# A change to a kernel

A Trainium2 kernel in raw Bass. Each change is traced through the code before it is run; then its result is given, and at the end why.

## The inputs

From the reference program:

~~~python
D_MODEL = 1024
BATCH = 1
SEQ = 512
DEPTH = 1
GRID_W = 64
HEAD_DIM = 64
ATTN_WIDTH = D_MODEL // 2
N_ATTN_HEADS = ATTN_WIDTH // HEAD_DIM
N_KV_HEADS = N_ATTN_HEADS // 4
KV_WIDTH = N_KV_HEADS * HEAD_DIM
SSM_WIDTH = D_MODEL // 2
SSM_HEAD_DIM = 64
SSM_HEADS = SSM_WIDTH // SSM_HEAD_DIM
SSM_GROUPS = 2
SSM_STATE = 128
SSM_CHUNK = 128
CONV_K = 5
XBC_WIDTH = SSM_WIDTH + 2 * SSM_GROUPS * SSM_STATE
D_MIX = ATTN_WIDTH + SSM_WIDTH
IN_SPLITS = (ATTN_WIDTH,
             ATTN_WIDTH + KV_WIDTH,
             ATTN_WIDTH + 2 * KV_WIDTH,
             ATTN_WIDTH + 2 * KV_WIDTH + SSM_WIDTH,
             ATTN_WIDTH + 2 * KV_WIDTH + SSM_WIDTH + XBC_WIDTH)
IN_WIDTH = IN_SPLITS[-1] + 2 * SSM_HEADS
Q_BLOCK = 128
ROPE_THETA = 10000.0
ROPE_AXIS_DIM = HEAD_DIM // 2
N_EXPERTS = 32
TOP_K = 4
D_EXPERT = D_MODEL
SWIGLU_LIMIT = 7.0
SWIGLU_ALPHA = 1.702
MOE_BLOCK = 128
EPS = 1e-6
kernel_name = "hymba_ssd_axial_gqa_moe_encoder"
_drawn_inputs = setup_inputs
def setup_inputs(seed: int = 0) -> dict:
    key = jax.random.key(seed)
    ks = jax.random.split(key, 24)
    f32 = jnp.float32
    nrm = lambda k, shape, s: jax.random.normal(k, shape, f32) * s
    gain = lambda k, shape: 1.0 + 0.02 * jax.random.normal(k, shape, f32)
    dt0 = jnp.exp(jax.random.uniform(ks[7], (DEPTH, 2, SSM_HEADS), f32) * (math.log(0.1) - math.log(0.001)) + math.log(0.001))
    return {
        "x": nrm(ks[0], (BATCH, SEQ, D_MODEL), 1.0),
        "norm_mix": gain(ks[1], (DEPTH, D_MODEL)),
        "w_in": nrm(ks[2], (DEPTH, D_MODEL, IN_WIDTH), D_MODEL ** -0.5),
        "q_norm": gain(ks[3], (DEPTH, HEAD_DIM)),
        "k_norm": gain(ks[4], (DEPTH, HEAD_DIM)),
        "conv_w": nrm(ks[5], (DEPTH, CONV_K, XBC_WIDTH), CONV_K ** -0.5),
        "conv_b": nrm(ks[6], (DEPTH, XBC_WIDTH), 0.02),
        "dt_bias": dt0 + jnp.log(-jnp.expm1(-dt0)),
        "a_log": jnp.log(jax.random.uniform(ks[8], (DEPTH, 2, SSM_HEADS), f32, 1.0, 16.0)),
        "d_skip": gain(ks[9], (DEPTH, SSM_HEADS)),
        "ssm_norm": gain(ks[10], (DEPTH, SSM_WIDTH)),
        "attn_norm": gain(ks[11], (DEPTH, ATTN_WIDTH)),
        "w_out": nrm(ks[12], (DEPTH, D_MIX, D_MODEL), D_MIX ** -0.5),
        "norm_ffn": gain(ks[13], (DEPTH, D_MODEL)),
        "w_router": nrm(ks[14], (DEPTH, D_MODEL, N_EXPERTS), D_MODEL ** -0.5),
        "b_router": nrm(ks[15], (DEPTH, N_EXPERTS), 0.01),
        "w_gate": nrm(ks[16], (DEPTH, N_EXPERTS, D_MODEL, D_EXPERT), D_MODEL ** -0.5),
        "b_gate": nrm(ks[17], (DEPTH, N_EXPERTS, D_EXPERT), 0.01),
        "w_up": nrm(ks[18], (DEPTH, N_EXPERTS, D_MODEL, D_EXPERT), D_MODEL ** -0.5),
        "b_up": nrm(ks[19], (DEPTH, N_EXPERTS, D_EXPERT), 0.01),
        "w_down": nrm(ks[20], (DEPTH, N_EXPERTS, D_EXPERT, D_MODEL), D_EXPERT ** -0.5),
        "b_down": nrm(ks[21], (DEPTH, N_EXPERTS, D_MODEL), 0.01),
    }
def setup_inputs(seed=0):
    import zlib
    import numpy as np
    out = dict(_drawn_inputs(seed))
    spreads = {}
    factors = {'d_skip': 13.317, 'b_router': 2.782, 'b_gate': 8.0, 'b_up': 24.381, 'b_down': 8.0}
    for name, (base, spread) in spreads.items():
        noise = np.random.default_rng([zlib.crc32(name.encode()), seed]).standard_normal(out[name].shape)
        drawn = base * np.exp(spread * noise) if base else spread * noise
        out[name] = __import__('jax').numpy.asarray(drawn.astype(out[name].dtype))
    for name, factor in factors.items():
        out[name] = (out[name] * factor).astype(out[name].dtype)
    return out
~~~

## The kernel

This version passes the check below. Parts that the changes do not touch are left out, as marked.

~~~python
import concourse.bass as bass
from concourse import mybir
from collections import namedtuple
from contextlib import ExitStack
import numpy as np
F32 = mybir.dt.float32
F32R = mybir.dt.float32r
I32 = mybir.dt.int32
U32 = mybir.dt.uint32
ALU = mybir.AluOpType
ACT = mybir.ActivationFunctionType
AX = mybir.AxisListType
P = 128
SEQ, DM = 512, 1024
NT = SEQ // P
KT = DM // P
HD = 64
NH, NKV = 8, 2
SH, SG, SN = 8, 2, 128
HPG = SH // SG
AW = NH * HD
KVW = NKV * HD
SW = SH * HD
GW = SW // SG
# ... lines 25 to 31 left out
NE, TOPK = 32, 4
# ... lines 33 to 36 left out
IW = 52
# ... lines 38 to 40 left out
SLOT = 4096
# ... lines 42 to 49 left out
FIXED = 2
# ... lines 51 to 71 left out
VISITS, AT = visits()
# ... lines 73 to 105 left out
            out += [(2, j - 1, r) for r in range(PIECES)]
    return out + [(2, NE - 1, r) for r in range(PIECES)]
TURNING = turning_uses()
# ... lines 109 to 115 stand in the diff
C_GM = C_REP + P
C_EPS = C_GM + MAX_GROUPS
C_ROW = C_EPS + 1
# ... lines 119 to 129 left out
def constants():
# ... lines 131 to 155 left out
    first = np.maximum(FIXED - row, 0) * f(1 << 15) - row
# ... lines 157 to 161 left out
def units():
# ... lines 163 to 165 left out
    u += ["q0", "kv0", "q1", "kv1"] + [f"cs{c}" for c in range(NT)] + ["tq0", "tk0"]
# ... lines 167 to 169 left out
    u += ["z1", "z2", "z3", "tq3", "tk3"]
    for c in range(NT):
        u += decay_units(c + 1) + [f"yd{c}"] + [f"sf{c}"] * (c < NT - 1) + [f"sb{c}"] * (c > 0)
# ... lines 173 to 202 stand in the diff
def hybrid_layer(nc, d, out, hn):
    ctx = ExitStack()
    with ctx:
        def sem(name):
            return ctx.enter_context(nc.semaphore(name))
        big = ctx.enter_context(nc.sbuf_tensor("ring", [P, 8 * SLOT], F32))
        ring, rows = big[:, 0:6 * SLOT], big[:, 6 * SLOT:8 * SLOT]
# ... lines 210 to 212 left out
        def take(n):
            at[0] += n
            assert at[0] <= REST, at[0]
            return rest[:, at[0] - n:at[0]]
        def cut(ap, *sizes):
            names = "abcd"[:len(sizes)]
            return ap.rearrange(f"p ({' '.join(names)}) -> p {' '.join(names)}", **dict(zip(names, sizes)))
        const = take(C_END)
        c_le, c_ge, c_gt, c_lt, ident, ones, iota = (const[:, n * P:(n + 1) * P] for n in range(7))
# ... lines 222 to 230 left out
        dtb, alog, dsk = take(2 * SH), take(2 * SH), take(SH)
# ... lines 232 to 235 left out
        pc_att, pc_ssm, pc_ffn = pcol[:, 56:60], pcol[:, 60:64], pcol[:, 64:72]
# ... lines 237 to 243 left out
        probs = [xsb_w[:, n * 512:n * 512 + 512] for n in range(4)]
# ... lines 245 to 252 left out
        posm = cut(vs_w[:, NT * NE * 2:NT * NE * 3], NT, NE)
# ... lines 254 to 258 left out
        xs = cut(xs_w, NT, SW)
# ... lines 260 to 262 left out
        xpad_w = take(2 * (SEQ + CONV - 1))
        xpad = cut(xpad_w, 2, SEQ + CONV - 1)
        ytmp = [xpad_w[:, n * 512:n * 512 + 512] for n in range(2)]
        QKW = (NH + NKV) * HD
        qk_w = take(3 * QKW + 2 * KVW)
        qk, qk2, qk3 = (qk_w[:, n * QKW:(n + 1) * QKW] for n in range(3))
# ... lines 269 to 275 stand in the diff
        mixsT = [cut(xc_w[:, n * 512:n * 512 + 512], SH // 2, P) for n in (4, 5)]
        ssq = take(NT); rstd = take(NT)
        dt_w = take(4 * NT * 16)
        dtr, dta, dtv, da = (cut(dt_w[:, n * NT * 16:(n + 1) * NT * 16], NT, 16) for n in range(4))
        ex = cut(take(NT * 48), NT, 48)
# ... lines 281 to 286 stand in the diff
        nmx = take(NT); ws = cut(take(NT * TOPK), NT, TOPK); wsum = take(NT); wrec = take(NT)
        items_f = cut(take(2 * IW), 2, IW)
        expert_i, over_i = take(NE), take(IW)
        over_n = take(1)
        idx_g = [take(1) for _ in range(2)]
        pay = [cut(take(NT * 2), NT, 2) for _ in range(2)]
        dmask = [cut(take(MAX_GROUPS * 2), MAX_GROUPS, 2) for _ in range(2)]
# ... lines 294 to 309 left out
        msk = cut(rt[:, 4, :], NT, NE)
# ... lines 311 to 316 left out
        x1 = cut(ring[:, SLOT:2 * SLOT], NT, DM)
# ... lines 318 to 320 left out
        ydsb = cut(ring[:, 2 * SLOT + 3072:2 * SLOT + 5120], NT, SW)
        w_out_s = cut(ring[:, 7 * 2048:9 * 2048], KT // 2, DM)
        ta = ring[:, 9 * 2048:10 * 2048]
        w_out_a = cut(ring[:, 10 * 2048:12 * 2048], KT // 2, DM)
        xn = cut(xc_w[:, 0:2 * DM], 2, DM)
        xd = [[w[:, n * 512:n * 512 + 512] for n in range(4)] for w in (ta, rows[:, 0:2048])]
        hrw = ta[:, 0:DM]
# ... lines 328 to 332 left out
        pair = [ctx.enter_context(nc.psum_tensor(f"pair{n}", [P, 1024], F32)) for n in range(4)]
        bank = [pair[n // 2][:, n % 2 * 512:n % 2 * 512 + 512] for n in range(8)]
# ... lines 335 to 340 left out
        def wait_full(eng, u):
            turn, b = where[u]
            eng.wait_ge(psum_full[b], turn + 1)
            return bank[b]
        def freed(ins, u):
            ins.then_inc(psum_free[where[u][1]], 1)
        def wait_taken(eng, u):
            turn, b = where[u]
            eng.wait_ge(psum_free[b], turn + 1)
# ... lines 350 to 352 left out
        s_woa, s_wos, s_wr, s_gffn = sem("w_out_attn_in"), sem("w_out_ssd_in"), sem("w_router_in"), sem("gain_ffn_in")
        s_xr = [sem(f"x{t}_again") for t in range(NT)]
        s_rstd, s_xn, s_pad0 = sem("rstd_ready"), sem("xn_ready"), sem("pads_zeroed")
        s_act, s_dve = sem("act_chain"), sem("dve_chain")
# ... lines 357 to 359 left out
        s_xdt, s_prev = sem("xdt_ready"), sem("prev_ready")
        s_qss, s_qrs, s_rot = sem("qk_copied"), sem("qk_rstd"), sem("qk_rotated")
        s_qsq = sem("qk_squares")
        s_zsig = sem("z_sigmoid")
        s_nb = sem("row_max")
        s_of, s_ofree = sem("attn_full"), sem("attn_taken")
# ... lines 366 to 372 stand in the diff
        s_wrg = sem("router_gained")
        s_key, s_prm, s_ovf = sem("keys_compared"), sem("order_columns"), sem("overflow_columns")
        s_tab, s_over, s_pay = sem("order_ready"), sem("overflow_ready"), sem("payload_ready")
# ... lines 376 to 392 left out
        hn_d = hn
# ... lines 394 to 396 left out
        def over(ap, k):
            return ap.unsqueeze(2).to_broadcast([P, ap.shape[1], k])
# ... lines 399 to 414 left out
        visit_at = [[visit(v) for v in vs_] for vs_ in AT]
# ... lines 416 to 490 left out
        def _(sp):
            def load(n, e):
                m, j, r = STREAM[n]
                turn, slot = at_piece[m, j, r]
                if turn:
                    piece_used(sp, n - NRING)
                sp.dma_start(pieces[slot], piece_source(m, e, r)).then_inc(s_raw[slot], 16)
            sp.dma_start(const, d["const"]).then_inc(s_const, 16)
            for t in range(NT):
                sp.dma_start(xsb[:, t, :], x_d[t]).then_inc(s_x[t], 16)
            for name, r0, n in (("norm_mix", 0, 8), ("conv_b", 8, 8), ("conv_w", 16, 40),
# ... lines 502 to 507 left out
                sp.dma_start(praw[r0:r0 + n, :], src).then_inc(s_par, 16)
            for n, (a, b) in enumerate(((XBC0, INW), (0, Z0), (Z0, XBC0))):
                sp.dma_start(w_in[:, :, a:b], w_in_d[:, :, a:b]).then_inc(s_win[n], 16)
                if n == 2:
                    sp.dma_start(w_out_a, w_out_d[:, 0:KT // 2, :]).then_inc(s_woa, 16)
                if n == 0:
                    for dst, src in ((dtb, d["dt_bias"][0].rearrange("a h -> (a h)")),
# ... lines 515 to 517 left out
                        sp.dma_start(dst, bc(src)).then_inc(s_rows, 16)
            wait_full(sp, f"z{NT - 1}")
            sp.dma_start(w_out_s, w_out_d[:, KT // 2:KT, :]).then_inc(s_wos, 16)
            for t in range(NT):
                sp.dma_start(x1[:, t, :], x_d[t]).then_inc(s_xr[t], 16)
            wait_full(sp, f"tk{NT - 1}")
            sp.dma_start(wr, d["w_router"][0].rearrange("(k p) n -> p k n", p=P)).then_inc(s_wr, 16)
            load(0, 0)
            load(1, 0)
            wait_full(sp, f"yd{NT - 1}")
            wait_full(sp, f"sb{NT - 1}")
            sp.dma_start(gffn, bc(d["norm_ffn"][0])).then_inc(s_gffn, 16)
            load(2, 0)
            load(3, 0)
            def store(t):
# ... lines 533 to 558 stand in the diff
            load(12, STREAM[12][1])
            store(NT - 1)
            for n in (13, 14):
                load(n, STREAM[n][1])
            sp.wait_ge(s_ost, 16 * NT)
            sp.wait_ge(s_hst, 16 * NT)
            wait_full(sp, f"lg{NT - 1}")
# ... lines 566 to 568 left out
            for n in range(NRING, len(STREAM)):
                m, j, r = STREAM[n]
                if j not in held:
                    if j == FIXED:
                        sp.wait_ge(s_tab, 1)
                    held[j] = position_expert(sp, j)
                load(n, held[j])
            sp.wait_ge(s_over, 1)
            def over_loads(q):
                sp.wait_ge(s_done, q + 1)
                e = over_expert(sp, q)
                for m in range(3):
                    src = d[BIASES[m]][0, e]
                    for k in range(NQ):
                        sp.dma_start(bias_x[k * TOK:(k + 1) * TOK, m * QW:(m + 1) * QW],
                                     bc(src[k * QW:(k + 1) * QW], TOK)).then_inc(s_bover, 16)
                for m in range(3):
                    for r in range(PIECES):
                        turn, slot = over_piece(q, m * PIECES + r)
                        sp.dma_start(pieces[slot], piece_source(m, e, r)).then_inc(s_raw[slot], 16)
# ... lines 589 to 594 stand in the diff
            for c in range(NT):
                for di, mask in enumerate((c_gt, c_lt)):
                    for g in range(SG):
# ... lines 598 to 601 left out
                            wait_full(pool, f"xT{NT - 1}b")
                        nc.gpsimd.tensor_tensor(
                            out=sm[k % 2], in0=times(mask, HPG),
# ... lines 605 to 623 stand in the diff
            nc.gpsimd.tensor_tensor(out=wr, in0=wr, in1=over(pc_ffn, NE), op=ALU.mult).then_inc(s_wrg, 1)
            wait_full(pool, f"yf{NT - 1}")
            wait_full(pool, f"os{NT - 1}b")
            nc.gpsimd.memset(xc_w[:, 2 * DM:4 * DM], 0.0).then_inc(s_zero, 1)
            pool.wait_ge(s_zero, 1)
            pool.wait_ge(s_of, NPAIR)
            p = nc.gpsimd
            p.tensor_copy(payload[:, :, :, 0], over(tok_c, NE)).then_inc(s_pay, 1)
            pool.wait_ge(s_hst, 16 * NT)
# ... lines 633 to 643 left out
            def scatter(vi):
# ... lines 645 to 648 left out
                for g in range(vi.G):
                    p.indirect_dma_start(
                        out=out_rows, out_offset=bass.IndirectOffsetOnAxis(ap=sidx[vi.ring][:, g:g + 1].bitcast(I32), axis=0),
                        in_=yrow_b[vi.b][:, g * QW:(g + 1) * QW], in_offset=None, bounds_check=SEQ * NQ - 1, oob_is_err=False,
                        compute_op=ALU.add).then_inc(s_scat, 16)
# ... lines 654 to 663 left out
            pool.wait_ge(s_ost, 16 * NT)
# ... lines 665 to 682 left out
        def _(act):
            chain = [0]
            def link(ins):
                chain[0] += 1
                ins.then_inc(s_act, 1)
                act.wait_ge(s_act, chain[0])
# ... lines 689 to 697 left out
            rms(rstd, ssq, DM).then_inc(s_rstd, 1)
# ... lines 699 to 723 left out
            def take_qkv(t):
# ... lines 725 to 732 left out
                nc.scalar.activation(qk2, qk, ACT.Square).then_inc(s_qsq, 1)
                act.wait_ge(s_qss, t + 2)
                rms(qrs, qss, HD).then_inc(s_qrs, 1)
# ... lines 736 to 773 left out
            for c in range(NT):
# ... lines 775 to 778 left out
                copy_out(f"yd{c}", ydsb[:, c, :])
            def weights(t):
                act.wait_ge(s_rt, t + 1)
# ... lines 782 to 794 stand in the diff
                        wait_full(act, f"p{s - 2}b")
                    for h in range(2):
                        ps = wait_full(act, f"s{s}{'ab'[h]}")
                        head = s % 4 * 2 + h
# ... lines 799 to 844 stand in the diff
                if back := before_turned(vi):
                    wait_unit(act, back.units[1])
                for h in range(2):
# ... lines 848 to 866 left out
            def weigh(vi):
                wait_unit_taken(act, vi.units[2])
                for g in range(vi.G):
                    y = yrow_b[vi.b][:, g * QW:(g + 1) * QW]
                    ins = nc.scalar.activation(y, y, ACT.Copy, scale=wv[vi.ring][:, g:g + 1])
                ins.then_inc(s_y, 1)
# ... lines 873 to 896 left out
        def _(dve):
            v = nc.vector
            chain = [0]
            def link(ins):
                chain[0] += 1
                ins.then_inc(s_dve, 1)
                dve.wait_ge(s_dve, chain[0])
            def tt(out, a, b, op=ALU.mult):
                return v.tensor_tensor(out=out, in0=a, in1=b, op=op)
            link(v.memset(xpad[:, :, 0:2], 0.0))
            v.memset(xpad[:, :, 2 + SEQ:4 + SEQ], 0.0).then_inc(s_pad0, 1)
            ps = wait_full(dve, "par")
            freed(v.tensor_copy(pcol, ps[:, 0:NPAR]), "par")
            wait_taken(dve, "par")
            for t in range(NT + 1):
                if t < NT:
# ... lines 913 to 915 left out
                    v.tensor_scalar(out=xn[:, t % 2, :], in0=xsb[:, t, :], scalar1=rstd[:, t:t + 1], scalar2=None,
                                    op0=ALU.mult).then_inc(s_xn, 1)
# ... lines 918 to 940 left out
            for n, ch in enumerate(CHANNELS):
# ... lines 942 to 945 left out
                for j in range(1, CONV):
                    ins = v.scalar_tensor_tensor(out=acc, in0=xpad[:, n % 2, j:j + SEQ],
# ... lines 948 to 957 left out
            def rotate(t):
                dve.wait_ge(s_qsq, t + 1)
                v.tensor_reduce(out=qss, in_=cut(qk2, 10, HD), axis=AX.X, op=ALU.add).then_inc(s_qss, 1)
# ... lines 961 to 966 left out
                for axis in range(2):
                    for x in range(2):
                        o = axis * 32 + x * 16
                        i_ = axis * 32 + (1 - x) * 16
                        ins = tt(cut(qk3, 10, HD)[:, :, o:o + 16], cut(qk, 10, HD)[:, :, i_:i_ + 16],
# ... lines 972 to 975 left out
                tt(qk3[:, 0:AW], qk3[:, 0:AW], qk2[:, 0:AW], ALU.add).then_inc(s_rot, 1)
            def by_head(ap):
                return cut(ap, SH, HD)
            seg = [0]
            def chunk(c):
# ... lines 981 to 996 left out
                tt(by_head(xwb), by_head(xdtb), over(ex[:, c, 24:32], HD)).then_inc(s_xdt, 1)
                wait_taken(dve, f"cb{c}")
                for di in range(2):
                    for g in range(SG):
                        k = seg[0]
                        wait_taken(dve, f"sg{c}{'fb'[di]}{g}")
                        if c >= 2 and k % 4 == 0:
                            wait_full(dve, f"yd{c - 2}")
                        tt(gdec[c % 2][k % 4], eseg[k % 2], times(cbm[:, di, g * P:(g + 1) * P], HPG)).then_inc(s_g, 1)
# ... lines 1006 to 1030 left out
            def carry_back():
                link(tt(by_head(ytmp[0]), by_head(prevb[2]), over(ex[:, 2, 40:48], HD)))
                link(tt(prevb[1], prevb[1], ytmp[0], ALU.add))
                link(tt(by_head(ytmp[0]), by_head(prevb[1]), over(ex[:, 1, 40:48], HD)))
# ... lines 1035 to 1049 stand in the diff
                else:
                    wait_full(dve, f"tk{NT - 1}")
                tt(mixs[i % 2], ytmp[0], zs[:, i, :]).then_inc(s_ys, 1)
            def choose(t):
                link(v.tensor_copy(ixf[:, t, :], ix8[:, t, :].bitcast(U32)))
                link(tt(chosen[:, t, :, :], times(iota[:, 0:NE], TOPK), over(ixf[:, t, 0:TOPK], NE), ALU.is_equal))
                v.tensor_reduce(out=msk[:, t, :], in_=chosen[:, t, :, :].rearrange("p k e -> p e k"), axis=AX.X,
                                op=ALU.add).then_inc(s_cnt, 1)
            def weigh(t):
                dve.wait_ge(s_rte, t + 1)
                link(v.reciprocal(wrec[:, t:t + 1], wsum[:, t:t + 1]))
                link(v.tensor_scalar(out=ws[:, t, :], in0=ws[:, t, :], scalar1=wrec[:, t:t + 1], scalar2=None,
                                     op0=ALU.mult))
                link(tt(weighed[:, t, :, :], chosen[:, t, :, :], over(ws[:, t, :], NE)))
                link(v.tensor_reduce(out=payload[:, t, :, 1], in_=weighed[:, t, :, :].rearrange("p k e -> p e k"),
                                     axis=AX.X, op=ALU.add))
            def place(out, before_, mask):
                return v.scalar_tensor_tensor(out=out, in0=cut(before_, out.shape[1], NE), scalar=1.0, in1=mask,
                                              op0=ALU.add, op1=ALU.mult)
            def onehot_tiles(vi, e, tiles):
                c = vi.G * TOK
                buf = cut((onehot_x if vi.off else onehot)[:, 0:NT * c], NT, c)
# ... lines 1072 to 1084 stand in the diff
                    for h in range(2):
                        ps = wait_full(dve, f"s{s}{'ab'[h]}")
                        ins = v.reduce_max(nb[s % 2][:, h:h + 1], ps[:, :], AX.X)
# ... lines 1088 to 1163 stand in the diff
                    wait_taken(dve, f"lg{t}")
                    link(v.max(m8[:, t, :], lg[:, t, :]))
# ... lines 1166 to 1171 stand in the diff
            freed(place(posm[:, NT - 1:NT, :], ps[:, 0:NE], msk[:, NT - 1:NT, :]), "cum")
            wait_taken(dve, "cum")
            def onehots(vi, e, tiles=range(NT)):
# ... lines 1175 to 1179 left out
            def index(vi):
# ... lines 1181 to 1184 left out
                v.tensor_scalar(out=idx_g[vi.b][0:c, :].bitcast(I32), in0=ps[0:c, 0:1], scalar1=FAR, scalar2=None,
                                op0=ALU.add).then_inc(s_idx, 1)
                v.tensor_tensor(out=dmask[vi.b][0:c, 0:vi.G, :],
                                in0=ps[0:c, 0:2].unsqueeze(1).to_broadcast([c, vi.G, 2]),
                                in1=gm_c[0:c, 0:vi.G].unsqueeze(2).to_broadcast([c, vi.G, 2]),
                                op=ALU.mult).then_inc(s_tfree[use[1]], 1)
# ... lines 1191 to 1200 left out
            def plus_bias(vi, dst, m):
                turn, n = vi.units[m]
                ps = wait_unit(dve, vi.units[m])
                tt(by_group(dst, vi), by_group(ps, vi), times(bias_x[:, m * QW:(m + 1) * QW], vi.G),
                   ALU.add).then_inc(s_ufree[n], 1)
# ... lines 1206 to 1216 left out
            def up(vi, lk):
# ... lines 1218 to 1224 left out
                v.scalar_tensor_tensor(out=ub[:, 0:w], in0=ub[:, 0:w], scalar=1.0, in1=sg_rows(vi)[:, 0:w], op0=ALU.add,
                                       op1=ALU.mult).then_inc(s_act_, 1)
# ... lines 1227 to 1282 left out
            for n in range(2):
                ins = v.tensor_scalar(out=rhs2[:, n, :], in0=ident[:, 0:IW], scalar1=icol[:, 2 + n:3 + n], scalar2=None,
# ... lines 1285 to 1346 left out
        def _(pe):
            T = nc.tensor
            def begin(u):
                turn, b = where[u]
                if turn:
                    pe.wait_ge(psum_free[b], turn)
                return bank[b]
            def end(ins, u):
                ins.then_inc(psum_full[where[u][1]], 1)
            def transposes(u, ins_):
                ps = begin(u)
                for n, a in enumerate(ins_):
                    k = a.shape[0]
                    last = T.transpose(ps[:, n * P:n * P + k], a, ident[0:k, 0:k])
                end(last, u)
# ... lines 1362 to 1448 left out
            for c in range(NT):
                decays(c + 1)
                wait_taken(pe, f"tb{c}")
                pe.wait_ge(s_xdt, c + 1)
# ... lines 1453 to 1468 left out
            def attend(p):
                i, j = divmod(p, 4)
                if i and j == 0:
                    pe.wait_ge(s_ofree, i)
                for h in range(2):
                    wait_taken(pe, f"p{p}{'ab'[h]}")
                kv = 2 * j // (NH // NKV)
                for kt in range(NT):
                    for h in range(2):
                        last = T.matmul(bank[7][h * HD:(h + 1) * HD, j * P:(j + 1) * P], vs[:, kt, kv * HD:(kv + 1) * HD],
                                        probsT[p % 2 * 2 + h][:, kt, :], start=(kt == 0), stop=(kt == NT - 1))
                last.then_inc(s_of, 1)
            def out_half(u, src, w, h, between=None):
                ps = begin(u)
                for k in range(KT // 2):
                    if between and k in between:
                        between[k]()
                    last = T.matmul(ps[:, :], src[:, k, :], w[:, k, h * 512:h * 512 + 512],
                                    start=(k == 0), stop=(k == KT // 2 - 1))
                end(last, u)
            def attn_squares(t):
                pe.wait_ge(s_sq, t + 1)
# ... lines 1491 to 1504 left out
            for s in range(STEPS):
                if s < NPAIR:
                    i, j = divmod(s, 4)
                    pss = [begin(f"s{s}{h}") for h in "ab"]
                    for h in range(2):
# ... lines 1510 to 1535 stand in the diff
                            ps = begin(f"{name}{c}")
                            for g in range(SG):
# ... lines 1538 to 1567 stand in the diff
                    for k in range(KT):
                        if k == KT // 2:
                            wait_taken(pe, f"th{t}b")
                        last = T.matmul(ps[:, 0:NE], hrT[:, k, :], wr[:, k, :], start=(k == 0), stop=(k == KT - 1))
                    end(last, f"lg{t}")
# ... lines 1573 to 1576 left out
            def turned(ins, use):
                ins.then_inc(s_tfull[use[1]], 1)
# ... lines 1579 to 1723 left out
def kernel(**inputs):
# ... lines 1725 to 1734 left out
    hn = nc.dram_tensor("normed_rows", (SEQ, DM), F32, kind="Internal").ap()
# ... lines 1736 to 1738 left out
~~~

## The check

Each version is built for the chip and then run in the instruction-level simulator with its race detector on. The run must end, and the outputs must be finite and agree with the reference within bounds. A version can fail by a data race, a semaphore race, a deadlock, NaN or inf, wrong values, a read of memory that it has not written, or a refusal by the build. The simulator fills memory that was never written with NaN and refuses most reads of bytes that still belong to an earlier tile.

## Change 1, to the kernel above

~~~diff
--- before.py
+++ after.py
@@ -109,7 +109,7 @@
 UNITS = product_units()
 STREAM = weight_stream()
 SETS = 3
-RING_AT = (0, 1, 12, 13, 16, 4, 5, 6, 7, 8, 2, 14, 15, 10, 11, 3, 9)
+RING_AT = (0, 1, 12, 13, 16, 4, 5, 6, 2, 7, 8, 14, 15, 10, 11, 3, 9)
 OVER_USES = [("d", 0), ("r", 0), ("x", 0), ("x", 1), ("a", 0), ("a", 1)]
 C_LE, C_GE, C_GT, C_LT, C_ID, C_ONE, C_IOTA = (n * P for n in range(7))
 C_REP = 7 * P
@@ -173,30 +173,31 @@
     for s in range(STEPS):
         if s < NPAIR:
             u += [f"s{s}a", f"s{s}b"]
-        if 1 <= s <= NPAIR:
-            u += [f"p{s - 1}a", f"p{s - 1}b"]
-        if turn_at(s, RS, 4) is not None:
-            u += [f"rs{turn_at(s, RS, 4)}"]
-        if turn_at(s, TS, 2) is not None:
-            u += [f"ts{turn_at(s, TS, 2)}"]
-        if turn_at(s, YO, 2) is not None:
-            i = turn_at(s, YO, 2)
+        if 0 <= s - PT < NPAIR:
+            u += [f"p{s - PT}a", f"p{s - PT}b"]
+        if (i := turn_at(s, RS, 4)) is not None:
+            u += [f"rs{i}"]
+        if (i := turn_at(s, TS, 3)) is not None:
+            u += [f"ts{i}"]
+        if (i := turn_at(s, YO, 3)) is not None:
             u += [f"yf{i}"] * (i > 0) + [f"yb{i}"] * (i < NT - 1)
-        if turn_at(s, OS, 2) is not None:
-            u += [f"os{turn_at(s, OS, 2)}{h}" for h in "ab"]
-        for first, names in ((OP, ("an{}", "op{}a", "op{}b", "th{}a")), (TH, ("th{}b",)), (LG, ("lg{}",))):
-            if turn_at(s, first, 4) is not None:
-                t = turn_at(s, first, 4)
-                for name in names:
-                    u += ["cue"] * (name == "op{}b" and t == NT - 1) + [name.format(t)]
+        if (i := turn_at(s, OS, 3)) is not None:
+            u += [f"os{i}{h}" for h in "ab"]
+        if (t := turn_at(s, OP, 4)) is not None:
+            u += [f"an{t}", f"op{t}a"] + ["cue"] * (t == NT - 1) + [f"op{t}b"]
+        if (t := turn_at(s, TH, 4)) is not None:
+            u += [f"th{t}a", f"th{t}b"]
+        if (t := turn_at(s, LG, 4)) is not None:
+            u += [f"lg{t}"]
     return u + ["cum", "cnt", "cnc", "rnk", "prm"]
 def decay_units(c):
     return [f"cb{c}"] + [f"sg{c}{d}{g}" for d in "fb" for g in range(SG)] if c < NT else []
 CHANNELS = (6, 7, 4, 5, 0, 1, 2, 3)
 NPAIR = NT * NH // 2
-YO, TS, OS = 1, 3, 5
-RS, OP, TH, LG = 5, 6, 7, 8
-STEPS = LG + 4 * (NT - 1) + 1
+PT, PV = 2, 3
+YO, TS, OS = 1, 4, 6
+RS, OP, TH, LG = 5, 8, 9, 10
+STEPS = LG + 4 * (NT - 1) + 2
 def turn_at(s, first, every):
     t, r = divmod(s - first, every)
     return t if r == 0 and 0 <= t < NT else None
@@ -269,7 +270,7 @@
         dtT = qk2[:, 0:SEQ]
         kd = cut(qk_w[:, 3 * QKW:], NKV, 2, HD)
         mixs = [qk_w[:, n * 512:n * 512 + 512] for n in range(2)]
-        junk = qk_w[:, 1024:1536]
+        junk, rsq = qk_w[:, 1024:1280], qk_w[:, 1280:1792]
         wr = cut(qk_w[:, 3 * QKW:], KT, NE)
         mixaT = [cut(xc_w[:, n * 512:n * 512 + 512], NH // 2, P) for n in range(2)]
         rsT, sqT = (xc_w[:, n * 512:n * 512 + 512] for n in (2, 3))
@@ -281,6 +282,7 @@
         qss = take(10); qrs = take(10)
         nb = [take(2) for _ in range(2)]
         sums = cut(take(2 * NH), 2, NH)
+        rsum = take(NH)
         nss = cut(take(3 * 8), 3, 8); nrs = cut(take(3 * 8), 3, 8)
         lg = cut(take(NT * NE), NT, NE)
         m8 = cut(take(NT * 8), NT, 8); ix8 = cut(take(NT * 8), NT, 8); ixf = cut(take(NT * 8), NT, 8)
@@ -366,7 +368,7 @@
         s_ys, s_yn = sem("ssd_rows"), sem("ssd_rstd")
         s_an, s_sq = sem("attn_rstd"), sem("attn_squares")
         s_rs, s_mixs = sem("sums_inverted"), sem("mix_ssd")
-        s_skip, s_y0, s_zg, s_wog = sem("skip_scaled"), sem("skip_added"), sem("z_gated"), sem("w_out_gained")
+        s_zg, s_wog = sem("z_gated"), sem("w_out_gained")
         s_x1n, s_h = sem("x1_rstd"), sem("h_ready")
         s_hst, s_ost = sem("h_stored"), sem("x1_stored")
         s_rt, s_rte, s_cnt = sem("logit_max"), sem("weights_exp"), sem("mask_ready")
@@ -533,26 +535,20 @@
                 wait_taken(sp, f"op{t}a")
                 wait_taken(sp, f"op{t}b")
                 sp.dma_start(out_d[t * P:(t + 1) * P, :], x1[:, t, :]).then_inc(s_ost, 16)
-            def store_normed(t):
-                sp.wait_ge(s_h, t + 1)
-                sp.dma_start(hn_d[t * P:(t + 1) * P, :], hrw).then_inc(s_hst, 16)
             store(0)
-            store_normed(0)
-            sp.wait_ge(s_y0, NT)
-            load(4, 0)
             sp.wait_ge(s_ys, NT)
             wait_full(sp, f"yf{NT - 1}")
-            for n in (5, 6, 7):
-                load(n, 0)
+            for n in (4, 5, 6, 7):
+                load(n, STREAM[n][1])
             store(1)
-            store_normed(1)
+            sp.wait_ge(s_h, 2)
+            wait_full(sp, "th1b")
+            sp.wait_ge(s_ost, 16 * 2)
+            load(8, STREAM[8][1])
             wait_full(sp, f"os{NT - 1}b")
-            for n in (8, 9):
+            for n in (9, 10):
                 load(n, STREAM[n][1])
-            sp.wait_ge(s_ost, 16 * 2)
-            load(10, STREAM[10][1])
             store(2)
-            store_normed(2)
             wait_full(sp, f"p{NPAIR - 1}b")
             load(11, STREAM[11][1])
             sp.wait_ge(s_of, NPAIR)
@@ -589,6 +585,12 @@
             overflow(sp, over_loads)
         @block.gpsimd
         def _(pool):
+            wait_taken(pool, "par")
+            pool.wait_ge(s_woa, 16)
+            wait_full(pool, "kv0")
+            for n in range(KT // 2):
+                nc.gpsimd.tensor_tensor(out=w_out_a[:, n, :], in0=w_out_a[:, n, :],
+                                        in1=pc_att[:, n:n + 1].to_broadcast([P, DM]), op=ALU.mult).then_inc(s_wog, 1)
             k = 0
             pool.wait_ge(s_da, 1)
             pool.wait_ge(s_const, 16)
@@ -605,19 +607,7 @@
                             in1=over(da[:, c, di * SH + g * HPG:di * SH + (g + 1) * HPG], P),
                             op=ALU.mult).then_inc(s_sm, 1)
                         k += 1
-            wait_taken(pool, "par")
-            pool.wait_ge(s_woa, 16)
-            for n in range(KT // 2):
-                nc.gpsimd.tensor_tensor(out=w_out_a[:, n, :], in0=w_out_a[:, n, :],
-                                        in1=pc_att[:, n:n + 1].to_broadcast([P, DM]), op=ALU.mult).then_inc(s_wog, 1)
-            pool.wait_ge(s_xdt, NT)
             for c in range(NT):
-                nc.gpsimd.tensor_tensor(out=cut(xs[:, c, :], SH, HD), in0=cut(xs[:, c, :], SH, HD), in1=over(dsk, HD),
-                                        op=ALU.mult).then_inc(s_skip, 1)
-            for c in range(NT):
-                wait_taken(pool, f"yd{c}")
-                pool.wait_ge(s_skip, c + 1)
-                nc.gpsimd.tensor_tensor(out=ydsb[:, c, :], in0=ydsb[:, c, :], in1=xs[:, c, :], op=ALU.add).then_inc(s_y0, 1)
                 pool.wait_ge(s_zsig, c + 1)
                 nc.gpsimd.tensor_tensor(out=zs[:, c, :], in0=zs[:, c, :], in1=xc[:, c, :], op=ALU.mult).then_inc(s_zg, 1)
             pool.wait_ge(s_wr, 16)
@@ -782,13 +772,10 @@
                 nc.scalar.activation(ws[:, t, :], m8[:, t, 0:TOPK], ACT.Exp, bias=nmx[:, t:t + 1],
                                      accum_out=wsum[:, t:t + 1]).then_inc(s_rte, 1)
             nc.scalar.preload_act_table_set(LN_AND_EXP)
+            def store_normed(t):
+                act.wait_ge(s_h, t + 1)
+                act.dma_start(hn_d[t * P:(t + 1) * P, :], hrw).then_inc(s_hst, 16)
             for s in range(STEPS):
-                if turn_at(s, OP, 4) is not None:
-                    i = turn_at(s, OP, 4)
-                    act.wait_ge(s_ofree, i + 1)
-                    if i:
-                        wait_full(act, f"an{i - 1}")
-                    nc.scalar.activation(sqT, mixaT[i % 2].rearrange("p a b -> p (a b)"), ACT.Square).then_inc(s_sq, 1)
                 if s < NPAIR:
                     act.wait_ge(s_nb, s + 1)
                     if s >= 2:
@@ -799,46 +786,44 @@
                         freed(nc.scalar.activation(probs[s % 2 * 2 + h], ps[:, :], ACT.Exp, scale=HD ** -0.5,
                                                    bias=nb[s % 2][:, h:h + 1],
                                                    accum_out=sums[:, s // 4 % 2, head:head + 1]), f"s{s}{'ab'[h]}")
-                if 1 <= s <= NPAIR:
-                    n = s - 1
+                if 0 <= s - PT < NPAIR:
+                    n = s - PT
                     if n >= 2:
                         act.wait_ge(s_of, n - 1)
                     ps = wait_full(act, f"p{n}a")
                     freed(nc.scalar.activation(probsT[n % 2 * 2], cut(ps[:, :], NT, P), ACT.Copy), f"p{n}a")
-                if turn_at(s, RS, 4) is not None:
-                    i = turn_at(s, RS, 4)
+                if (i := turn_at(s, RS, 4)) is not None:
                     if i:
                         act.wait_ge(s_ofree, i)
                     copy_out(f"rs{i}", rsT)
-                if turn_at(s, YO + 1, 2) is not None:
-                    i = turn_at(s, YO + 1, 2)
+                if (i := turn_at(s, RS + 2, 4)) is not None:
+                    act.wait_ge(s_ofree, i + 1)
+                    nc.scalar.activation(sqT, mixaT[i % 2].rearrange("p a b -> p (a b)"), ACT.Square).then_inc(s_sq, 1)
+                if (i := turn_at(s, YO + 2, 3)) is not None:
                     act.wait_ge(s_ys, i + 1)
                     for g in range(SG):
                         col = i * SG + g
-                        link(nc.scalar.activation(junk[:, 0:GW], mixs[i % 2][:, g * GW:(g + 1) * GW], ACT.Square,
+                        link(nc.scalar.activation(junk, mixs[i % 2][:, g * GW:(g + 1) * GW], ACT.Square,
                                                   accum_out=nss[:, 1, col:col + 1]))
                     rms(nrs[:, 1, i * SG:(i + 1) * SG], nss[:, 1, i * SG:(i + 1) * SG], GW).then_inc(s_yn, 1)
-                if turn_at(s, OP, 4) is not None:
-                    t = turn_at(s, OP, 4)
+                if (t := turn_at(s, OP, 4)) is not None:
                     ps = wait_full(act, f"an{t}")
                     freed(nc.scalar.activation(nrs[:, 0, t:t + 1], ps[:, 0:1], ACT.Ln, scale=1.0 / AW, bias=eps_c), f"an{t}")
                     wait_taken(act, f"an{t}")
                     nc.scalar.activation(nrs[:, 0, t:t + 1], nrs[:, 0, t:t + 1], ACT.Exp, scale=-0.5).then_inc(s_an, 1)
-                    if t == NT - 1:
-                        for c in range(t):
-                            weights(c)
+                if (t := turn_at(s, TH, 4)) is not None:
                     if t:
                         wait_full(act, f"lg{t - 1}")
                         act.wait_ge(s_hst, 16 * t)
                     else:
                         wait_full(act, f"sb{NT - 1}")
                     copy_out(f"th{t}a", hrT[:, 0:4, :])
-                    wait_taken(act, f"op{t}a")
-                    wait_taken(act, f"op{t}b")
                     link(nc.scalar.activation(hrw, x1[:, t, :], ACT.Square, accum_out=nss[:, 2, t:t + 1]))
                     rms(nrs[:, 2, t:t + 1], nss[:, 2, t:t + 1], DM).then_inc(s_x1n, 1)
-            act.wait_ge(s_h, NT)
-            act.dma_start(hn_d[(NT - 1) * P:NT * P, :], hrw).then_inc(s_hst, 16)
+                if (t := turn_at(s, LG + 1, 4)) is not None:
+                    store_normed(t)
+                    if t < NT - 1:
+                        weights(t)
             weights(NT - 1)
             def take_rows(vi):
                 c = vi.G * TOK
@@ -1035,15 +1020,15 @@
                 tt(prevb[0], prevb[0], ytmp[0], ALU.add).then_inc(s_prev, 1)
                 dve.wait_ge(s_prev, 1)
             def combine(i):
-                dve.wait_ge(s_y0, i + 1)
-                total = ydsb[:, i, :]
+                wait_taken(dve, f"yd{i}")
+                link(tt(by_head(ytmp[0]), by_head(xs[:, i, :]), over(dsk, HD)))
+                link(tt(ytmp[0], ytmp[0], ydsb[:, i, :], ALU.add))
                 for name, col, has in (("yf", 0, i > 0), ("yb", 8, i < NT - 1)):
                     if has:
                         ps = wait_full(dve, f"{name}{i}")
                         freed(tt(by_head(ytmp[1]), by_head(ps[:, :]), over(ex[:, i, col:col + 8], HD)), f"{name}{i}")
                         wait_taken(dve, f"{name}{i}")
-                        link(tt(ytmp[0], total, ytmp[1], ALU.add))
-                        total = ytmp[0]
+                        link(tt(ytmp[0], ytmp[0], ytmp[1], ALU.add))
                 dve.wait_ge(s_zg, i + 1)
                 if i >= 2:
                     wait_full(dve, f"ts{i - 2}")
@@ -1072,13 +1057,46 @@
                 for t in tiles:
                     v.tensor_scalar(out=buf[:, t, :], in0=iota[:, 0:c], scalar1=vi.off + 1.0,
                                     scalar2=posm[:, t, bass.ds(e, 1)], op0=ALU.add, op1=ALU.is_equal)
+            def add_rows(u, t, scaled):
+                for h in range(2):
+                    ps = wait_full(dve, f"{u}{t}{'ab'[h]}")
+                    part = x1[:, t, h * 512:h * 512 + 512]
+                    if scaled:
+                        wait_taken(dve, f"os{t}{'ab'[h]}")
+                        ins = v.scalar_tensor_tensor(out=part, in0=ps[:, :], scalar=nrs[:, 0, t:t + 1], in1=part,
+                                                     op0=ALU.mult, op1=ALU.add)
+                    else:
+                        ins = tt(part, ps[:, :], part, ALU.add)
+                    freed(ins, f"{u}{t}{'ab'[h]}")
             for s in range(STEPS):
-                if turn_at(s, TS + 1, 2) is not None:
-                    i = turn_at(s, TS + 1, 2)
+                if (i := turn_at(s, RS + 2, 4)) is not None:
+                    wait_taken(dve, f"rs{i}")
+                    dve.wait_ge(s_of, 4 * i + 4)
+                    if i >= 2:
+                        wait_full(dve, f"op{i - 2}b")
+                    tt(mixaT[i % 2], cut(bank[7][:, :], NH // 2, P), cut(rsT, NH // 2, P)).then_inc(s_ofree, 1)
+                if (i := turn_at(s, TS, 3)) is not None:
+                    dve.wait_ge(s_yn, i + 1)
+                    tt(cut(mixs[i % 2], SG, GW), cut(mixs[i % 2], SG, GW), over(nrs[:, 1, i * SG:(i + 1) * SG], GW)
+                       ).then_inc(s_mixs, 1)
+                if (i := turn_at(s, TS + 1, 3)) is not None:
                     ps = wait_full(dve, f"ts{i}")
                     if i >= 2:
                         wait_full(dve, f"os{i - 2}b")
                     freed(tt(mixsT[i % 2], cut(ps[:, :], 4, P), over(pc_ssm, P)), f"ts{i}")
+                if (t := turn_at(s, OS + 1, 3)) is not None:
+                    dve.wait_ge(s_xr[t], 16)
+                    add_rows("os", t, False)
+                if (t := turn_at(s, OP + 1, 4)) is not None:
+                    if t == NT - 1:
+                        for c in range(t):
+                            weigh(c)
+                        ps = wait_full(dve, "cue")
+                        freed(place(posm[:, 0:t, :], ps[:, 0:t * NE], msk[:, 0:t, :]), "cue")
+                        wait_taken(dve, "cue")
+                        onehot_tiles(visit_at[0][0], 0, range(t))
+                    dve.wait_ge(s_an, t + 1)
+                    add_rows("op", t, True)
                 if s < NPAIR:
                     if s >= 2:
                         wait_taken(dve, f"s{s - 2}b")
@@ -1088,76 +1106,35 @@
                     link(ins)
                     v.tensor_scalar(out=nb[s % 2], in0=nb[s % 2], scalar1=-HD ** -0.5, scalar2=None,
                                     op0=ALU.mult).then_inc(s_nb, 1)
-                if 1 <= s <= NPAIR:
-                    n = s - 1
+                if s == 0:
+                    carry_back()
+                if 0 <= s - PT < NPAIR:
+                    n = s - PT
                     if n >= 2:
                         dve.wait_ge(s_of, n - 1)
                     ps = wait_full(dve, f"p{n}b")
                     freed(v.tensor_copy(probsT[n % 2 * 2 + 1], cut(ps[:, :], NT, P)), f"p{n}b")
-                if s == 0:
-                    carry_back()
-                if turn_at(s, RS - 1, 4) is not None:
-                    i = turn_at(s, RS - 1, 4)
+                if (i := turn_at(s, RS - 1, 4)) is not None:
                     wait_taken(dve, f"s{4 * i + 3}b")
                     if i:
-                        wait_full(dve, f"an{i - 1}")
+                        wait_full(dve, f"rs{i - 1}")
                     else:
                         dve.wait_ge(s_zg, NT)
-                    v.reciprocal(by_head(sqT), over(sums[:, i % 2, :], HD)).then_inc(s_rs, 1)
-                if s == LG + 4 * (NT - 2) + 1:
-                    for c in range(NT - 1):
-                        choose(c)
-                if turn_at(s, RS, 4) is not None:
-                    i = turn_at(s, RS, 4)
-                    wait_taken(dve, f"rs{i}")
-                    dve.wait_ge(s_of, 4 * i + 4)
-                    if i >= 2:
-                        wait_full(dve, f"op{i - 2}b")
-                    tt(mixaT[i % 2], cut(bank[7][:, :], NH // 2, P), cut(rsT, NH // 2, P)).then_inc(s_ofree, 1)
-                if turn_at(s, TS, 2) is not None:
-                    i = turn_at(s, TS, 2)
-                    dve.wait_ge(s_yn, i + 1)
-                    tt(cut(mixs[i % 2], SG, GW), cut(mixs[i % 2], SG, GW), over(nrs[:, 1, i * SG:(i + 1) * SG], GW)
-                       ).then_inc(s_mixs, 1)
-                if turn_at(s, YO, 2) is not None:
-                    combine(turn_at(s, YO, 2))
-                if turn_at(s, OS, 2) is not None:
-                    t = turn_at(s, OS, 2)
-                    dve.wait_ge(s_xr[t], 16)
-                    for h in range(2):
-                        u = f"os{t}{'ab'[h]}"
-                        ps = wait_full(dve, u)
-                        part = x1[:, t, h * 512:h * 512 + 512]
-                        freed(tt(part, ps[:, :], part, ALU.add), u)
-                if turn_at(s, OP, 4) is not None:
-                    t = turn_at(s, OP, 4)
-                    if t == NT - 1:
-                        ps = wait_full(dve, "cue")
-                        freed(place(posm[:, 0:t, :], ps[:, 0:t * NE], msk[:, 0:t, :]), "cue")
-                        wait_taken(dve, "cue")
-                        onehot_tiles(visit_at[0][0], 0, range(t))
-                    dve.wait_ge(s_an, t + 1)
-                    for h in range(2):
-                        wait_taken(dve, f"os{t}{'ab'[h]}")
-                        u = f"op{t}{'ab'[h]}"
-                        ps = wait_full(dve, u)
-                        part = x1[:, t, h * 512:h * 512 + 512]
-                        freed(v.scalar_tensor_tensor(out=part, in0=ps[:, :], scalar=nrs[:, 0, t:t + 1], in1=part,
-                                                     op0=ALU.mult, op1=ALU.add), u)
-                if turn_at(s, TH, 4) is not None:
-                    t = turn_at(s, TH, 4)
+                    link(v.reciprocal(rsum, sums[:, i % 2, :]))
+                    v.tensor_copy(by_head(rsq), over(rsum, HD)).then_inc(s_rs, 1)
+                if (i := turn_at(s, YO + 1, 3)) is not None:
+                    combine(i)
+                if (t := turn_at(s, LG, 4)) is not None:
                     ps = wait_full(dve, f"th{t}b")
+                    if t:
+                        wait_full(dve, f"lg{t - 1}")
                     freed(v.tensor_copy(hrT[:, 4:8, :], cut(ps[:, :], 4, P)), f"th{t}b")
                     dve.wait_ge(s_x1n, t + 1)
                     if t == 0:
                         dve.wait_ge(s_gffn, 16)
                     v.scalar_tensor_tensor(out=hrw, in0=x1[:, t, :], scalar=nrs[:, 2, t:t + 1], in1=gffn,
                                            op0=ALU.mult, op1=ALU.mult).then_inc(s_h, 1)
-                if turn_at(s, LG, 4) is not None:
-                    t = turn_at(s, LG, 4)
-                    if t == NT - 1:
-                        for c in range(t):
-                            weigh(c)
+                if (t := turn_at(s, LG + 1, 4)) is not None:
                     ps = wait_full(dve, f"lg{t}")
                     freed(v.scalar_tensor_tensor(out=lg[:, t, :], in0=ps[:, 0:NE], scalar=nrs[:, 2, t:t + 1], in1=brow,
                                                  op0=ALU.mult, op1=ALU.add), f"lg{t}")
@@ -1166,6 +1143,11 @@
                     v.tensor_scalar(out=nmx[:, t:t + 1], in0=m8[:, t, 0:1], scalar1=-1.0, scalar2=None,
                                     op0=ALU.mult).then_inc(s_rt, 1)
                     link(v.max_index(ix8[:, t, :].bitcast(U32), m8[:, t, :], lg[:, t, :]))
+                if s == NPAIR + 1:
+                    choose(0)
+                    choose(1)
+                if s == LG + 1 + 4 * (NT - 2):
+                    choose(NT - 2)
             choose(NT - 1)
             weigh(NT - 1)
             ps = wait_full(dve, "cum")
@@ -1510,26 +1492,20 @@
                         r = slice(h * HD, (h + 1) * HD)
                         end(T.matmul(pss[h][:, :], qT[r, j, i * P:(i + 1) * P], kT[r, 2 * j // (NH // NKV), :],
                                      start=True, stop=True), f"s{s}{'ab'[h]}")
-                if 1 <= s <= NPAIR:
+                if 0 <= s - PT < NPAIR:
+                    n = s - PT
                     for h in range(2):
-                        wait_taken(pe, f"s{s - 1}{'ab'[h]}")
-                        transposes(f"p{s - 1}{'ab'[h]}",
-                                   [probs[(s - 1) % 2 * 2 + h][:, n * P:(n + 1) * P] for n in range(NT)])
-                if turn_at(s, RS, 4) is not None:
-                    i = turn_at(s, RS, 4)
+                        wait_taken(pe, f"s{n}{'ab'[h]}")
+                        transposes(f"p{n}{'ab'[h]}", [probs[n % 2 * 2 + h][:, k * P:(k + 1) * P] for k in range(NT)])
+                if (i := turn_at(s, RS, 4)) is not None:
                     pe.wait_ge(s_rs, i + 1)
-                    ps = begin(f"rs{i}")
-                    for n in range(NH // 2):
-                        last = T.transpose(ps[:, n * P:(n + 1) * P], sqT[:, n * P:(n + 1) * P], ident)
-                    end(last, f"rs{i}")
-                if 2 <= s <= NPAIR + 1:
-                    attend(s - 2)
-                if turn_at(s, TS, 2) is not None:
-                    i = turn_at(s, TS, 2)
+                    transposes(f"rs{i}", [rsq[:, n * P:(n + 1) * P] for n in range(NH // 2)])
+                if 0 <= s - PV < NPAIR:
+                    attend(s - PV)
+                if (i := turn_at(s, TS, 3)) is not None:
                     pe.wait_ge(s_mixs, i + 1)
                     transposes(f"ts{i}", [mixs[i % 2][:, n * P:(n + 1) * P] for n in range(4)])
-                if turn_at(s, YO, 2) is not None:
-                    c = turn_at(s, YO, 2)
+                if (c := turn_at(s, YO, 3)) is not None:
                     pe.wait_ge(s_prev, 1)
                     for name, prev, has in (("yf", prevf, c > 0), ("yb", prevb, c < NT - 1)):
                         if has:
@@ -1538,30 +1514,24 @@
                                 last = T.matmul(ps[:, g * GW:(g + 1) * GW], xc[:, 6 + g, c * P:(c + 1) * P],
                                                 prev[c][:, g * GW:(g + 1) * GW], start=True, stop=True)
                             end(last, f"{name}{c}")
-                if turn_at(s, OS, 2) is not None:
-                    t = turn_at(s, OS, 2)
+                if (t := turn_at(s, OS, 3)) is not None:
                     wait_taken(pe, f"ts{t}")
                     pe.wait_ge(s_wos, 16)
                     for h in range(2):
                         out_half(f"os{t}{'ab'[h]}", mixsT[t % 2], w_out_s, h)
-                if turn_at(s, OP, 4) is not None:
-                    t = turn_at(s, OP, 4)
+                if (t := turn_at(s, OP, 4)) is not None:
                     pe.wait_ge(s_ofree, t + 1)
                     pe.wait_ge(s_wog, KT // 2)
                     begin(f"an{t}")
                     out_half(f"op{t}a", mixaT[t % 2], w_out_a, 0, {2: lambda: attn_squares(t)})
                     if t == NT - 1:
                         before_last_tile()
-                    def first_rows():
-                        wait_taken(pe, f"op{t}a")
-                        transposes(f"th{t}a", [x1[:, t, n * P:(n + 1) * P] for n in range(4)])
-                    out_half(f"op{t}b", mixaT[t % 2], w_out_a, 1, {3: first_rows})
-                if turn_at(s, TH, 4) is not None:
-                    t = turn_at(s, TH, 4)
-                    wait_taken(pe, f"op{t}b")
-                    transposes(f"th{t}b", [x1[:, t, n * P:(n + 1) * P] for n in range(4, 8)])
-                if turn_at(s, LG, 4) is not None:
-                    t = turn_at(s, LG, 4)
+                    out_half(f"op{t}b", mixaT[t % 2], w_out_a, 1)
+                if (t := turn_at(s, TH, 4)) is not None:
+                    for h in range(2):
+                        wait_taken(pe, f"op{t}{'ab'[h]}")
+                        transposes(f"th{t}{'ab'[h]}", [x1[:, t, n * P:(n + 1) * P] for n in range(4 * h, 4 * h + 4)])
+                if (t := turn_at(s, LG, 4)) is not None:
                     wait_taken(pe, f"th{t}a")
                     pe.wait_ge(s_wrg, 1)
                     ps = begin(f"lg{t}")
~~~

### Trace

1. Inventory, in diff order.
- `RING_AT`: stream entries 8, 9, 10 go from slots 2, 7, 8 order to 2, 7, 8 at n = 8, 9, 10 (before: 7, 8, 2 at n = 7+1.., that is 2 came tenth).
- `units()` and constants: `PT, PV = 2, 3`; YO/TS/OS every 3; OP 8, TH 9, LG 10; `STEPS` = 10 + 12 + 2 = 24.
- `junk` is 256 columns, `rsq` is `qk_w[1280:1792]`, `rsum` is new. `s_skip` and `s_y0` go.
- SP: `store_normed` leaves; loads 4 to 10 are regrouped under other waits.
- Pool: `w_out_a` scaling moves first; the skip work goes.
- ACT: `store_normed`, squares at RS+2, and the TH block loses two `wait_taken`.
- DVE: `combine` adds the skip, `add_rows` is new, blocks are reordered.
- PE: transposes at PT, attend at PV, th a/b together.

2. Schedule with NPAIR = 16. p runs at s = 2..17 and attend at 3..18. YO is 1, 4, 7, 10; TS 4, 7, 10, 13; OS 6, 9, 12, 15. RS is 5, 9, 13, 17; OP 8, 12, 16, 20; TH 9, 13, 17, 21; LG 10, 14, 18, 22. PE issues s, p, rs, ts, yf/yb, os, an/op, th, lg, the same order as `units()`.

3. Does the s/p/attend pipeline stall? ACT at s waits `p{s-2}b` full, and PE issues that at step s after `s{s}b`, needing only `s{s-2}` taken. Attend(4) at s = 7 needs `s_ofree` 1. DVE gives it at the head of s = 7 after `s_of` 4, from attend(3) at s = 6. The last is `s_of` 16 at s = 18, used at s = 19. No cycle.

4. Does the SSD chain close? `carry_back` is in s = 0. PE makes yb0 at s = 1, `combine(0)` is at s = 2, and the ACT norm is at YO+2 = 3. DVE `s_mixs` is at s = 4 and PE ts0 at s = 4. Mid trip: combine(2) at s = 8 waits `ts0` full. Last: combine(3) at 11, norm 12, TS 13. Each producer comes earlier or is on another queue in the same step.

5. PSUM banks. `bank[7]` is attention's; the line assigning the others is left out, so seven in rotation is assumed. At s = 9, os1a and os1b then follow op0a and op0b. DVE frees those at the head of s = 9 by `add_rows("op", 0, True)`, before `reduce_max` of s9. p8b at s = 10 follows os1a, freed at the head of s = 10. No blockage.

6. `rsq` sits in old `qk3`, past mixs (0:1024) and junk (1024:1280), before wr at 1920. Its first write is at s = 4, after the rotated rows were transposed. Rewrite at s = 8 waits `rs0` full. `rsum` is written under `link`, then read by the copy, so the read-after-write hazard the Trainium skill's VectorE page warns of is closed by the semaphore.

7. Does `sqT` (xc channel 3) get overwritten before Pool's gating reads `xc`? ACT writes it at s = 7 after `s_ofree` 1, and DVE at s = 4 did `dve.wait_ge(s_zg, NT)`. Ordered. Its rewrite at s = 11 follows ACT's own `an0` wait at s = 8. rsT at s = 9 waits `s_ofree` 1.

8. SP slots of 2048 floats. Load 8 hits slot 2 = ring 4096:6144 = x1 rows 0 and 1. Waits are `s_h` 2 (hence `s_x1n` 2), `th1b` full and `s_ost` 32. All readers are covered. Slots 7 and 8 (`w_out_s`) wait `os3b`. Slots 5 and 6 (`ydsb`) wait `s_ys` 4. What else lies in slots 16 and 4 is partly left out; entry 4 now waits later than before.

9. Pool. `wait_full(pool, "kv0")` precedes the s_sm work. PE's first decays call is left out, so its place against kv0 is unseen. The operands are SBUF, legal for Pool. `combine` reads unscaled `xs` with `over(dsk, HD)`, value xs*dsk + ydsb, the same sum. Removed `s_y0` is replaced by `wait_taken(dve, f"yd{i}")`.

10. Router. choose(0) and choose(1) at s = 17, choose(2) at 19 and lg2 handled at 19. `before_last_tile` at s = 20 wants three masks. weights(2) on ACT at s = 19 precedes weigh(2) on DVE at 21. Whether `payload` shares bytes with Pool's memset is left out.

11. hrw. ACT's square writes it at TH after `lg{t-1}` full and `s_hst` 16t. DVE overwrites after `s_x1n`. `act.dma_start` waits `s_h`. Ordered.

12. The TH block on ACT. Removed: `wait_taken(act, f"op{t}a")` and `wait_taken(act, f"op{t}b")`. Kept: `activation(hrw, x1[:, t, :], ACT.Square ...)`, which reads all 1024 columns. What orders it after DVE's second-half add? Only `copy_out(f"th{t}a", ...)`, and PE makes th{t}a after `wait_taken(pe, f"op{t}a")` alone; the `op{t}b` wait comes with h = 1, after th{t}a.

13. t = 0, s = 9: ACT first waited `s_nb` 10. DVE posts that after the `add_rows` of the same step on its FIFO queue. Covered. t = 1, s = 13: `s_nb` 14, covered likewise.

14. t = 2, s = 17: `s < NPAIR` is false, so no `s_nb` wait. ACT waits before TH:
- `s_of` 14 and `p15a` full.
- `s_ofree` 3 (DVE s = 15) and `rs3` full (`s_rs` 4, DVE s = 16).
- `lg1` full, `s_hst` 32, and th2a.
None follows op2b's add, which DVE does at the head of s = 17.

15. Could bank reuse order it? Units run p14a, p14b, an2, op2a, op2b, p15a, p15b, rs3, th2a. Seven before th2a is p14b, taken at s = 16; seven before rs3 is p14a; before p15a it is os3a. None is op2b. PE's attend(14) needs only p14b. So DVE's write of `x1[:, 2, 512:1024]` and ACT's read of it have no path.

16. t = 3, s = 21: th3a is preceded by op3b, cue, op3a, an3, lg2, th2b, th2a; the seventh back is th2a. ACT waits `lg2` full, `s_hst` 48 and th3a. Again nothing names op3b taken. DVE's op3b add follows op3a's directly, while four transposes and a 512-column copy precede the square. The timing is often harmless, but that is not an order; the engines have separate streams that synchronise only by semaphores, as the Trainium skill's architecture page states.

17. Weighing. No deadlock, space or value fault appears in the printed lines. The unordered pair on x1's second half, for t = 2 and then t = 3, exists on every schedule. A detector that follows semaphores should report it at t = 2. The remaining doubt is the unseen body of `copy_out` and the bank assignment. The forecast is a data race between DVE's `op2b` add and ACT's square.

Verdict before the run: it fails with a data race (chance of passing: 27 in 100).

### Result

The version failed with a data race.

~~~text
RaceCondition: Single-core race (core 0)
READ(ring) without proper synchronization with prior op WRITE(ring) which is DVE instruction #294, but this READ is only synchronized with DVE instructions through #293.
Prior Instruction I-4063 : DVE TensorScalarPtr wait:S[psum_free4]>=22 out=[dt.float32@ring_set+6656:[[32768, 128], [1, 512]]] in=[dt.float32@pair1_set+512:[[1024, 128], [1, 512]], dt.float32@rest_set+18921:[[20440, 128], [1, 1]], dt.float32@ring_set+6656:[[32768, 128], [1, 512]]] op0=AluOpType.mult reverse0=False op1=AluOpType.add reverse1=False apply_transpose=False is_tensor_scalar_addr=False is_scalar_tensor_tensor=True is_tensor_tensor_scan=False negate_second_output=False  update:S[psum_free3]++1
Current Instruction I-2807 : ACT Activation out=[dt.float32@ring_set+18432:[[32768, 128], [1, 1024]], dt.float32@rest_set+18913:[[20440, 128], [1, 1]]] in=[dt.float32@ring_set+6144:[[32768, 128], [1, 1024]], 0, 1, 0] func=ActivationFunctionType.Square  update:S[act_chain]++1
~~~

## Trying a fix

Steps 12, 14 and 15 found this. DVE #294, `ring_set+6656`, is the `op2b` add into `x1[:, 2, 512:1024]`, updating `psum_free3`; ACT's Square reads 1024 columns from 6144, synchronized only through #293. Its removed `op{t}b` wait must return for every t, including step 16's t = 3.

~~~diff
--- before.py
+++ after.py
@@ -819,4 +819,5 @@
                         wait_full(act, f"sb{NT - 1}")
                     copy_out(f"th{t}a", hrT[:, 0:4, :])
+                    wait_taken(act, f"op{t}b")
                     link(nc.scalar.activation(hrw, x1[:, t, :], ACT.Square, accum_out=nss[:, 2, t:t + 1]))
                     rms(nrs[:, 2, t:t + 1], nss[:, 2, t:t + 1], DM).then_inc(s_x1n, 1)
~~~

The wait follows the increment carried by the second-half add; the first half is already ordered through `th{t}a`. DVE does `op{t}b` at the head of the same step and needs only `s_an` and, at t = 3, `s_rte` 3 and `cue`, all supplied earlier, so no cycle appears. No space or count changes. The remaining risk is a later fault the race hid, likely around the early `choose` buffers or the moved Pool work, whose placement is left out. Chance of passing: 80 in 100.

The patched version passed the check.

The run confirms that the restored wait removes the race and that nothing else fails the check; the patched version was not run on a chip. The patch cures the fault: the Square now starts only after the second-half add. The try's "must return for every t" is too strict, since by step 13 the `s_nb` wait already orders t = 0 and t = 1; only t = 2 and t = 3 need a new order. PE could instead wait for `op{t}b` before `th{t}a`. The try's "needs only" list, `s_an` and at t = 3 `s_rte` and `cue`, is incomplete: `add_rows` also waits for the `op{t}` products to be full and the `os{t}` units to be taken.

## Why change 1 failed

The deciding rule is the Trainium skill's architecture page: engines have separate instruction streams and order only through semaphores. Before the change, ACT's own waits on both halves protected the Square. A chip could square a stale or partly written half and give a wrong `nss`, `nrs` and `hrw`. This depends on timing: PE transposes and an ACT copy run first.

The trace in hindsight. The trace's forecast of failure was right, by the right cause. Steps 12 to 15 decided it.

Step 1 is false in "go from slots 2, 7, 8 order": entries 8, 9, 10 were 7, 8, 2 before. Step 3 is false in "needing only `s{s-2}` taken": `transposes` calls `begin`, which also waits until the bank's previous unit is taken. Step 15 is false in "attend(14) needs only p14b": its loop waits for `p14a` and `p14b`. None of these affects the finding.

Step 5 assumed seven rotating banks. The message fits it: `op2b` is on bank 3 and its `os2b` wait on bank 4, and `op2b` comes 27 units after `os2b`, which is 6 modulo 7. Steps 8 to 10 left layout, the first `decays` call and `payload` open. The patched version keeps those lines, so the simulator finds no fault there. The restored wait also covers the unordered pair that step 16 found at t = 3.

To carry over. When a wait for a two-part result is deleted because another engine's output seems to imply it, check which parts that output waited for. Then repeat the check in the trips after a loop's own handshake, such as `s_nb` under `s < NPAIR`, has ended.
